# A change to a kernel

A Trainium2 kernel in Tile for eight cores. Each change is traced through the code before it is run; then its result is given, and at the end why.

## The inputs

From the reference program:

~~~python
D_MODEL = 2048
BATCH = 1
SEQ = 256
DEPTH = 1
MEM_LEN = 256
HEAD_DIM = 128
CONV_WIDTH = D_MODEL // 2
ATTN_WIDTH = D_MODEL - CONV_WIDTH
N_ATTN_HEADS = ATTN_WIDTH // HEAD_DIM
CONV_KERNEL = 31
MOBA_BLOCK = 256
MOBA_TOPK = 3
MOBA_Q_CHUNK = 16
N_XATTN_HEADS = 4
XATTN_HEAD_DIM = 128
XATTN_WIDTH = N_XATTN_HEADS * XATTN_HEAD_DIM
D_FF = 5632
ROPE_THETA = 10000.0
RMS_EPS = 1e-6
LN_EPS = 1e-5
FFN_RES_SCALE = 0.5
IN_PROJ_WIDTH = 2 * CONV_WIDTH + 3 * ATTN_WIDTH
NEG_INF = -1e30
kernel_name = 'hybrid_conformer_moba_macaron_layer'
_drawn_inputs = setup_float32
def setup_float32(seed: int = 0) -> dict:
    key = jax.random.key(0)
    ks = jax.random.split(key, 26)
    L = DEPTH
    def w(k, shape, fan_in):
        return jax.random.normal(k, shape, jnp.float32) * (fan_in ** -0.5)
    def gain(k, n):
        return 1.0 + 0.05 * jax.random.normal(k, (L, n), jnp.float32)
    def small(k, shape):
        return 0.02 * jax.random.normal(k, shape, jnp.float32)
    return {
        'x': jax.random.normal(ks[0], (BATCH, SEQ, D_MODEL), jnp.float32),
        'mem': jax.random.normal(ks[1], (BATCH, MEM_LEN, D_MODEL), jnp.float32),
        'ffn1_pre_g': gain(ks[2], D_MODEL),
        'ffn1_w_gu': w(ks[3], (L, D_MODEL, 2 * D_FF), D_MODEL),
        'ffn1_w_down': w(ks[4], (L, D_FF, D_MODEL), D_FF),
        'ffn1_post_g': gain(ks[5], D_MODEL),
        'mix_pre_g': gain(ks[6], D_MODEL),
        'w_in': w(ks[7], (L, D_MODEL, IN_PROJ_WIDTH), D_MODEL),
        'conv_w_dw': w(ks[8], (L, CONV_KERNEL, CONV_WIDTH), CONV_KERNEL),
        'conv_b_dw': small(ks[9], (L, CONV_WIDTH)),
        'conv_ln_g': gain(ks[10], CONV_WIDTH),
        'conv_ln_b': small(ks[11], (L, CONV_WIDTH)),
        'w_out': w(ks[12], (L, CONV_WIDTH + ATTN_WIDTH, D_MODEL), CONV_WIDTH + ATTN_WIDTH),
        'mix_post_g': gain(ks[13], D_MODEL),
        'xattn_pre_g': gain(ks[14], D_MODEL),
        'mem_g': gain(ks[15], D_MODEL),
        'xattn_w_q': w(ks[16], (L, D_MODEL, XATTN_WIDTH), D_MODEL),
        'xattn_w_kv': w(ks[17], (L, D_MODEL, 2 * XATTN_WIDTH), D_MODEL),
        'xattn_w_o': w(ks[18], (L, XATTN_WIDTH, D_MODEL), XATTN_WIDTH),
        'xattn_post_g': gain(ks[19], D_MODEL),
        'ffn2_pre_g': gain(ks[20], D_MODEL),
        'ffn2_w_gu': w(ks[21], (L, D_MODEL, 2 * D_FF), D_MODEL),
        'ffn2_w_down': w(ks[22], (L, D_FF, D_MODEL), D_FF),
        'ffn2_post_g': gain(ks[23], D_MODEL),
    }
def setup_float32(seed=0):
    import zlib
    import numpy as np
    out = dict(_drawn_inputs(seed))
    spreads = {}
    factors = {'conv_ln_b': 4.165, 'ffn2_pre_g': 2.994, 'ffn2_post_g': 4.301}
    for name, (base, spread) in spreads.items():
        noise = np.random.default_rng([zlib.crc32(name.encode()), seed]).standard_normal(out[name].shape)
        drawn = base * np.exp(spread * noise) if base else spread * noise
        out[name] = __import__('jax').numpy.asarray(drawn.astype(out[name].dtype))
    for name, factor in factors.items():
        out[name] = (out[name] * factor).astype(out[name].dtype)
    return out
def setup_inputs():
    return {k: jnp.asarray(v).astype(jnp.bfloat16) for k, v in setup_float32(0).items()}
~~~

## The kernel

This version passes the check below. Parts that the changes do not touch are left out, as marked.

~~~python
import numpy as np
import concourse.bass as bass
from concourse import mybir
from concourse.masks import make_identity
ALL = ("core_a", "core_b", "hbm")
P = 128
NCH = 16
FF = 704
BF = mybir.dt.bfloat16
F32 = mybir.dt.float32
AF = mybir.ActivationFunctionType
OP = mybir.AluOpType
AX = mybir.AxisListType
GROUPS = [list(range(8))]
WINDOW = 3
def input_shard_spec():
    return {
        "ffn1_w_down": (None, ALL, None),
        "ffn2_w_down": (None, ALL, None),
        "conv_w_dw": (None, None, ALL),
        "conv_b_dw": (None, ALL),
        "conv_ln_g": (None, ALL),
        "conv_ln_b": (None, ALL),
        "xattn_w_kv": (None, None, ALL),
    }
def _rope_tables():
    inv = 1.0 / (10000.0 ** (np.arange(0, 128, 2, dtype=np.float32) / np.float32(128)))
    ang = np.arange(256, dtype=np.float32)[:, None] * inv[None, :].astype(np.float32)
    c, s = np.cos(ang).T.astype(np.float32), np.sin(ang).T.astype(np.float32)
    t = np.zeros((128, 2, 256), np.float32)
    t[:64, 0], t[64:, 0] = c, c
    t[:64, 1], t[64:, 1] = s, -s
    return t
def kernel(tc, ins, outs):
    nc = tc.nc
    out = outs[0]
    PE, ACT, DVE, POOL, SP = nc.tensor, nc.scalar, nc.vector, nc.gpsimd, nc.sync
    pid = SP.partition_id()
    rope_dram = nc.inline_tensor(_rope_tables(), "rope_tables")
    SYNC = mybir.DependencyInfo(mybir.DependencyClass.Sync, mybir.DependencyReason.DATA)
    import contextlib
    with contextlib.ExitStack() as es:
        pool = es.enter_context(tc.sbuf_pool(name="per", bufs=1))
        tmp = es.enter_context(tc.sbuf_pool(name="tmp", bufs=1))
        pp = es.enter_context(tc.psum_pool(name="pp", bufs=1))
        def T(shape, dt, name, **k):
            return pool.tile(shape, dt, name=name, **k)
        def PS(shape, dt=F32, tag="big"):
            return pp.tile(shape, dt, name="ps_" + tag, tag=tag, bufs={"big": 6, "sm": 2}[tag])
# ... lines 50 to 52 left out
        def S(t, fn):
            plan.append((t, len(plan), fn))
        def run_plan():
            for _, _, fn in sorted(plan, key=lambda e: e[:2]):
                fn()
            plan.clear()
        def L(dst, src, window=WINDOW):
            d = SP.dma_start(out=dst, in_=src)
            if hold:
                tc.add_manual_dep(d.ins, hold.pop().ins.name, SYNC, reason="pace")
            if len(loads) >= window:
                tc.add_manual_dep(d.ins, loads[-window].ins.name, SYNC, reason="pace")
            loads.append(d)
        g1a = T([16, P], BF, "g1a")
        ACT.dma_start(out=g1a[:], in_=ins["ffn1_pre_g"][0].rearrange("(c p) -> c p", p=P))
        xT = T([P, NCH, 256], BF, "xT", tag="xT")
# ... lines 69 to 74 left out
        def gu_tiles(n):
            w = ins[f"ffn{n}_w_gu"][0].rearrange("k (two n) -> k two n", two=2)
            ts = []
            for c in range(NCH):
                t = T([P, 2, FF], BF, f"wgu_{n}_{c}", tag=f"wgu{c}")
                L(t[:], w[c * P:(c + 1) * P, :, bass.ds(pid * FF, FF)], WINDOW)
                ts.append(t)
            return ts
# ... lines 83 to 96 left out
        hT = T([P, 6, 256], BF, "hT")
# ... lines 98 to 108 left out
        wina = [T([P, 4, 3, P], BF, f"win{g}", tag=f"win{g}") for g in range(4)]
        def Lwin(ts, s0, s1):
            for g in range(4):
                for s in range(s0, s1):
                    L(ts[g][:, :, s - s0, :], win_d[g * 512:(g + 1) * 512, s, bass.ds(pid * P, P)].rearrange("(c p) n -> p c n", p=P), 4)
# ... lines 114 to 131 left out
        def Lxo(q):
            for s in range(2):
                L(wxo[q][:, s * 1024:(s + 1) * 1024], wxo_d[:, q, s * 1024:(s + 1) * 1024], 4)
# ... lines 135 to 141 left out
        ident = T([P, P], BF, "ident")
# ... lines 143 to 169 left out
        def bc_tok(g, n=16):
            return g.unsqueeze(2).broadcast_to([P, NCH, n])
        def bc_chunk(r):
            return r.unsqueeze(1).broadcast_to([P, NCH, 16])
        def rows_T(rows, g, dst, q, tag="sm"):
            pt = PS([P, 4, 256], BF, tag)
            for j in range(4):
                c = q * 4 + j
                for h in range(2):
                    PE.transpose(pt[:, j, h * P:(h + 1) * P], rows[h][:, c * P:(c + 1) * P], ident[:])
            for j in range(4):
                c = q * 4 + j
                if j % 2:
                    ACT.activation(dst[:, c, :], pt[:, j, :], AF.Copy, scale=g[:, c:c + 1])
                else:
                    DVE.tensor_scalar(dst[:, c, :], pt[:, j, :], g[:, c:c + 1], None, op0=OP.mult)
        def rows_rms(rows, rB, h, t):
            def squares():
                ss = tmp.tile([P, 2], F32, name="ss", bufs=2)
                for q in range(2):
                    s = slice(q * 1024, (q + 1) * 1024)
                    junk = tmp.tile([P, 1024], BF, name="junk", tag="gl_s", bufs=2)
# ... lines 192 to 195 left out
                st = tmp.tile([P, 1], F32, name="sst", bufs=2)
                DVE.tensor_tensor(st[:], ss[:, 0:1], ss[:, 1:2], op=OP.add)
                rs = tmp.tile([P, 1], F32, name="rs1", bufs=2)
                ACT.activation(rs[:], st[:], AF.Ln, bias=eps_r[:], scale=1.0 / 2048)
                ACT.activation(rs[:], rs[:], AF.Exp, scale=-0.5)
                dg = tmp.tile([P, P], F32, name="dgr", bufs=2)
                DVE.tensor_scalar(dg[:], ident[:], rs[:], None, op0=OP.mult)
                S_[h] = dg
            def spread():
                pr = PS([P, P], F32, "sm")
                PE.matmul(pr[:], lhsT=ones_f[:], rhs=S_[h][:], start=True, stop=True)
                DVE.tensor_copy(rB[:, h * P:(h + 1) * P], pr[:])
            S_ = [None, None]
            S(t, squares)
            S(t + 6, spread)
        def sigmoid(e, g):
            ACT.activation(e, g, AF.Exp, scale=-1.0)
            ACT.activation(e, e, AF.Ln, bias=1.0)
            ACT.activation(e, e, AF.Exp, scale=-1.0)
        class GateUp:
            def __init__(self, w, rhs, rB, h):
                self.w, self.rhs, self.rB, self.h = w, rhs, rB, h
                self.banks = [PS([P, 2, 2, P]) for _ in range(3)]
                self.started = set()
            def mm(self, j, c):
                r = self.banks[j // 2][:, j % 2]
                w = self.w
                if j < 5:
                    for u in range(2):
                        st = j // 2 not in self.started
                        self.started.add(j // 2)
                        PE.matmul(r[:, u, :], lhsT=w[c][:, u, j * P:(j + 1) * P], rhs=self.rhs(c), start=st, stop=(c == NCH - 1), skip_group_check=True)
                else:
                    assert 2 in self.started
                    for u in range(2):
                        PE.matmul(r[u * 64:(u + 1) * 64, 0, :], lhsT=w[c][:, u, 640:704], rhs=self.rhs(c), start=False, stop=(c == NCH - 1), skip_group_check=True, tile_position=(0, u * 64))
            def k_major(self, c):
                for j in (4, 0, 1, 2, 3):
                    self.mm(j, c)
            def m_major(self, c0, ts):
                for t, b in zip(ts, (2, 0, 1)):
                    def step(b=b):
                        for j in (2 * b, 2 * b + 1):
                            for c in range(0 if j == 5 else c0, NCH):
                                self.mm(j, c)
                        self.evac(b)
                    S(t, step)
            def evac(self, b):
                r = self.banks[b]
                gs = tmp.tile([P, 2, 2, P], F32, name="gl_s", tag="gl_s", bufs=2)
                gc = tmp.tile([P, 2, P], F32, name="gl_g", bufs=2)
                e = tmp.tile([P, 2, P], F32, name="gl_e", bufs=2)
                cols = slice(self.h * P, (self.h + 1) * P)
                hTb = hT[:, 2 * b:2 * b + 2, cols]
                rB = self.rB
                if b < 2:
                    DVE.tensor_tensor(gs[:].rearrange("p a b t -> p (a b) t"), r[:].rearrange("p a b t -> p (a b) t"), rB.unsqueeze(1).broadcast_to([P, 4, P]), op=OP.mult)
                    DVE.tensor_scalar(gc[:], gs[:, :, 0, :], -40.0, None, op0=OP.max)
                    sigmoid(e[:], gc[:])
                    flush()
                    DVE.tensor_tensor(gs[:, :, 1, :], gc[:], gs[:, :, 1, :], op=OP.mult)
                    fins.append(lambda: DVE.tensor_tensor(hTb, gs[:, :, 1, :], e[:], op=OP.mult))
                else:
                    DVE.tensor_tensor(gs[:, 0], r[:, 0], rB.unsqueeze(1).broadcast_to([P, 2, P]), op=OP.mult)
                    DVE.tensor_tensor(gs[:, 1, 0, :], r[:, 1, 0, :], rB, op=OP.mult)
                    DVE.tensor_scalar(gc[:, 0, :], gs[:, 0, 0, :], -40.0, None, op0=OP.max)
                    DVE.tensor_scalar(gc[64:128, 1, :], gs[0:64, 1, 0, :], -40.0, None, op0=OP.max)
                    sigmoid(e[:, 0, :], gc[:, 0, :])
                    sigmoid(e[64:128, 1, :], gc[64:128, 1, :])
                    flush()
                    DVE.tensor_tensor(gs[:, 0, 1, :], gc[:, 0, :], gs[:, 0, 1, :], op=OP.mult)
                    DVE.tensor_tensor(gs[64:128, 1, 1, :], gc[64:128, 1, :], gs[64:128, 1, 0, :], op=OP.mult)
                    def fin():
                        DVE.tensor_tensor(hTb[:, 0, :], gs[:, 0, 1, :], e[:, 0, :], op=OP.mult)
                        DVE.tensor_tensor(hTb[64:128, 1, :], gs[64:128, 1, 1, :], e[64:128, 1, :], op=OP.mult)
                    fins.append(fin)
        fins = []
        def flush():
            while fins:
                fins.pop(0)()
        Y = [None, None]
        def new_Y(h, nm):
            Y[h] = T([P, 8, NCH, 16], BF, f"Y{h}_{nm}", tag=f"Y{h}")
            return Y[h]
        evac_flip = [0]
        def evac_Y(y, m0, ps, on=None):
            o = y[:, :, m0:m0 + 4, :].rearrange("p s m t -> p m s t")
            i = ps[:].rearrange("p (m s t) -> p m s t", m=4, s=8)
            evac_flip[0] ^= 1
            if on == "dve" or on is None and evac_flip[0]:
                DVE.tensor_copy(o, i)
            else:
                ACT.copy(o, i)
        def down(w, hT, h, y, t, tag="big", on=None, t_last=None, order=(4, 5, 0, 1, 2, 3)):
            def group(q, ks):
                for j in range(4):
                    m = q * 4 + j
                    for k in ks:
                        PE.matmul(pd[q][:, j * P:(j + 1) * P], lhsT=w[k][:, m * P:(m + 1) * P], rhs=hT[:, k, h * P:(h + 1) * P],
                                  start=(j == 0 and k == order[0]), stop=(k == order[-1]), skip_group_check=True)
            pd = [None] * 4
            def early(q):
                pd[q] = PS([P, 512], F32, tag)
                group(q, order[:4])
            def late(q):
                group(q, order[4:])
                evac_Y(y(), q * 4, pd[q], on)
            def whole(q):
                pd[q] = PS([P, 512], F32, tag)
                group(q, order)
                evac_Y(y(), q * 4, pd[q], "dve" if t_last and q == 3 else on)
            S(t, lambda: early(0))
            S(t + 1.0, lambda: early(1))
            S(t + 2.1, lambda: late(0))
            S(t + 2.6, lambda: late(1))
            S(t + 3.2, lambda: whole(2))
            S(t_last or t + 4.8, lambda: whole(3))
        def reduce_scatter(h, y, nm):
            R = T([P, NCH, 16], BF, f"R{h}_{nm}", tag=f"R{h}")
            with tc.collective(replica_groups=GROUPS, shared_outs=[R[:].rearrange("p c t -> p (c t)")], shared_ins=[y[:].rearrange("p s c t -> p s (c t)")], sems=1, stream=f"s{h}") as cc:
                src, dst = y[:].rearrange("p s c t -> p s (c t)"), R[:].rearrange("p c t -> p (c t)")
                inc = cc.remote_dma_broadcast_einops(dst, src, remote_sem=cc.sems[0], reduce="R p S n -> S p n", op=OP.add)
                cc.wait_inc(cc.sems[0], inc, acquire=[dst], acquire_for_writing=[src])
            return R
        def all_gather(h, u, nm, rv=None):
            U = T([P, 8, NCH, 16], BF, f"U{h}_{nm}", tag=f"U{h}")
            dst, src = U[:].rearrange("p r c t -> p r (c t)"), u[:].rearrange("p c t -> p (c t)")
            if rv is None:
                with tc.collective(replica_groups=GROUPS, shared_outs=[dst], sems=1, stream=f"s{h}") as cc:
                    inc = cc.remote_dma_broadcast_einops(dst, src, remote_sem=cc.sems[0], repeat="R p n -> S p R n")
# ... lines 326 to 334 left out
        class Stats:
            def __init__(self, h):
                self.h = h
            def squares(self, v):
                self.sq = tmp.tile([P, NCH, 16], BF, name=f"st_sq{self.h}")
                sq_ins.append(ACT.activation(self.sq[:], v, AF.Square))
            def sums(self):
                self.ps = PS([P, 16], F32, "sm")
                for c in range(NCH):
                    PE.matmul(self.ps[:], lhsT=ones_d[:], rhs=self.sq[:, c, :], start=(c == 0), stop=(c == NCH - 1))
            def rsqrt(self):
                self.sums()
                r = tmp.tile([P, 16], F32, name=f"st_r{self.h}", bufs=2)
                ACT.activation(r[:], self.ps[:], AF.Ln, bias=eps_r[:])
                ACT.activation(r[:], r[:], AF.Exp, scale=-0.5)
                self.r = r
        def post_norm(y, gname, hprev, nm, h, t, done, pre=None):
            st = Stats(h)
            def first():
                st.squares(y())
                st.t1 = tmp.tile([P, NCH, 16], F32, name=f"pn_t1{h}", tag=f"wa{h}")
                DVE.tensor_tensor(st.t1[:], y(), bc_tok(GV[gname]), op=OP.mult)
            def last():
                hn = T([P, NCH, 16], F32, f"hres{h}_{nm}", tag=f"hres{h}_{'ab'[ord(nm) % 2]}")
                t2 = tmp.tile([P, NCH, 16], F32, name=f"pn_t2{h}", tag=f"wb{h}")
                DVE.tensor_tensor(t2[:], st.t1[:], bc_chunk(st.r[:]), op=OP.mult)
                DVE.tensor_tensor(hn[:], t2[:], hprev(), op=OP.add)
                u = None
                if pre is not None:
                    u = tmp.tile([P, NCH, 16], BF, name=f"pr_u{h}")
                    DVE.tensor_tensor(u[:], hn[:], bc_tok(GV[pre]), op=OP.mult)
                done(hn, u)
# ... lines 367 to 369 left out
        def pre_scale(v, h, t, done):
            st = Stats(h)
            S(t, lambda: st.squares(v()))
            S(t + 0.5, st.rsqrt)
            S(t + 0.9, lambda: done(st.r))
# ... lines 375 to 379 left out
        gA = GateUp(wgu1, lambda c: xT[:, c, 0:P], rBx[:, 0:P], 0)
        gB = GateUp(wgu1, lambda c: xT[:, c, P:256], rBx[:, P:256], 1)
        tk = 7.3
        def K(g, c):
            nonlocal tk
            S(tk, lambda: g.k_major(c))
            tk += 0.66
        nb = 0
        for c in range(12):
            K(gA, c)
            if c % 3 != 2:
                K(gB, nb)
                nb += 1
        for c in range(nb, 11):
            K(gB, c)
        gA.m_major(12, (23.6, 25.5, 26.6))
        gB.m_major(11, (27.7, 29.7, 37.5))
        S(30.5, flush)
        S(38.3, flush)
        gT = T([P, 8, NCH], F32, "gT")
        g2T = T([P, 64], F32, "g2T")
        GV = {v: gT[:, i, :] for i, v in enumerate(vecs)}
# ... lines 402 to 404 left out
        def gains():
            pst = PS([P, P], BF, "sm")
            PE.transpose(pst[:], g1[:], ident[:])
            DVE.tensor_copy(gT[:].rearrange("p a b -> p (a b)"), pst[:])
            for i in (1, 7):
                DVE.tensor_scalar(gT[:, i, :], gT[:, i, :], 0.5, None, op0=OP.mult)
            pst = PS([P, 64], BF, "sm")
            PE.transpose(pst[:], g2[:], ident[0:64, 0:64])
            DVE.tensor_copy(g2T[:], pst[:])
        S(17, gains)
        def diags():
            for k in range(31):
                DVE.tensor_scalar(diag[:, k, :], ident[:], g2T[:, 16 + k:17 + k], None, op0=OP.mult)
        S(18.5, diags)
        h0 = [T([P, NCH, 16], F32, f"h0_{h}", tag=f"hres{h}_a") for h in range(2)]
        def own_rows():
            pt = PS([P, NCH, 32], BF, "sm")
            for c in range(NCH):
                PE.transpose(pt[:, c, :], xo[:, c * P:(c + 1) * P], ident[0:32, 0:32])
            for h in range(2):
                DVE.tensor_copy(h0[h][:], pt[:, :, h * 16:(h + 1) * 16])
        S(38.7, own_rows)
        h1, h2, h3 = [None, None], [None, None], [None, None]
        U1, U2 = [None, None], [None, None]
        Rs = [None, None]
        uu, rr_ = [None, None], [None, None]
        def ffn_down(w, hT, h, t, tag, nm, t_last=None):
            S(t - 0.01, lambda: new_Y(h, nm))
            down(w, hT, h, lambda: Y[h], t, tag, "act" if tag == "sm" else None, t_last)
            def rs():
                Rs[h] = reduce_scatter(h, Y[h], nm)
            S(t_last + 0.5 if t_last else t + 6.6, rs)
        def into_mixer(h, t):
            def done(hn, u):
                h1[h], uu[h] = hn, u
            post_norm(lambda: Rs[h][:], "ffn1_post_g", lambda: h0[h][:], "1", h, t, done, "mix_pre_g")
            def ag(r):
                U1[h] = all_gather(h, uu[h], "m", r)
            pre_scale(lambda: h1[h][:], h, t + 2.0, ag)
        ffn_down(wd1, hT, 0, 31.0, "sm", "f1")
        ffn_down(wd1, hT, 1, 38.8, "big", "f1", 46.5)
        S(47.0, lambda: L(wd5[64:128, :], ins["ffn2_w_down"][0, 640:704, :]))
        into_mixer(0, 45.0)
        into_mixer(1, 59.4)
        ybuf = T([P, 30 + 256], BF, "ybuf")
# ... lines 450 to 455 left out
        MIX = ("wc0", "wc8", "glu", "wq0", "cv0", "cv1", "wq8", "co", "cs", "sh", "wq12", "rope", "sc", "sm", "n1", "sm2", "pT", "n2", "val", "wo1", "n3", "wo2", "rs")
        def mixer(h, t):
# ... lines 458 to 460 left out
            def ht(shape, dt, name, tag=None):
                c_[name] = tmp.tile(shape, dt, name=f"{name}{h}", tag=f"{tag or name}{h}")
                return c_[name]
            def win_conv(c0):
                if c0 == 0:
                    c_["psG"] = PS([P, 2, P])
                for c in range(c0, c0 + 8):
                    for s in (1, 0):
                        PE.matmul(c_["psG"][:, s, :], lhsT=winc[c // 4][:, c % 4, s, :], rhs=U1[h][0][:, :, c, :], start=(c == 0 and s == 1), stop=(c == NCH - 1), skip_group_check=True)
            def win_qkv(c0, n=8):
                if c0 == 0:
                    c_["psA"] = PS([P, 3, P])
                for c in range(c0, c0 + n):
                    for s in (0, 1, 2):
                        PE.matmul(c_["psA"][:, s, :], lhsT=wina[c // 4][:, c % 4, s, :], rhs=U1[h][0][:, :, c, :], start=(c == 0 and s == 0), stop=(c == NCH - 1), skip_group_check=True)
            def conv_glu():
                rB = U1[h][1]
                gs = ht([P, 2, P], F32, "cv_s", "wa")
                DVE.tensor_tensor(gs[:], c_["psG"][:], rB.unsqueeze(1).broadcast_to([P, 2, P]), op=OP.mult)
                gc = ht([P, P], F32, "cv_g")
                DVE.tensor_scalar(gc[:], gs[:, 1, :], -40.0, None, op0=OP.max)
                sigmoid(gc[:], gc[:])
                rr = ht([P, 2, P], F32, "rr", "wb")
                DVE.tensor_tensor(rr[:], rope[:, :, t0:t0 + P], rB.unsqueeze(1).broadcast_to([P, 2, P]), op=OP.mult)
                DVE.tensor_tensor(ybuf[:, 30 + t0:30 + t0 + P], gc[:], gs[:, 0, :], op=OP.mult)
            def conv(k0, k1):
                if k0 == 0:
                    c_["pc"] = PS([P, P])
                for k in range(k0, k1):
                    PE.matmul(c_["pc"][:], lhsT=diag[:, k, :], rhs=ybuf[:, t0 + k:t0 + k + P], start=(k == 0), stop=(k == 30))
            def roping():
                psA, rr = c_["psA"], c_["rr"]
                m1 = ht([P, 2, P], F32, "rp1", "wc")
                DVE.tensor_tensor(m1[:], psA[:, 0:2, :], rr[:, 0:1, :].broadcast_to([P, 2, P]), op=OP.mult)
                m2 = ht([P, 2, P], F32, "rp2")
                for a, b in ((0, 64), (64, 0)):
                    DVE.tensor_tensor(m2[a:a + 64], psA[b:b + 64, 0:2, :], rr[b:b + 64, 1:2, :].broadcast_to([64, 2, P]), op=OP.mult)
                DVE.tensor_tensor(qT[:, t0:t0 + P], m1[:, 0, :], m2[:, 0, :], op=OP.add)
                DVE.tensor_tensor(kT[:, t0:t0 + P], m1[:, 1, :], m2[:, 1, :], op=OP.add)
                DVE.tensor_tensor(ht([P, P], BF, "vT")[:], psA[:, 2, :], U1[h][1], op=OP.mult)
            def conv_out():
                yc = ht([P, 2, P], F32, "yc")
                ACT.activation(yc[:, 1, :], c_["pc"][:], AF.Square, bias=conv_b)
                ACT.activation(yc[:, 0, :], c_["pc"][:], AF.Identity, bias=conv_b)
            nk = (h + 1) * P
            def scores():
                c_["pS"] = PS([P, nk])
                PE.matmul(c_["pS"][:], lhsT=qT[:, t0:t0 + P], rhs=kT[:, 0:nk], start=True, stop=False, skip_group_check=True)
                PE.matmul(c_["pS"][:, t0:t0 + P], lhsT=ident[:], rhs=mask[:], start=False, stop=True, skip_group_check=True)
                c_["pv"] = PS([P, P], BF, "sm")
                PE.transpose(c_["pv"][:], c_["vT"][:], ident[:])
                ACT.copy(Vn[:, h, :], c_["pv"][:])
            def conv_stats():
                c_["pstat"] = PS([1, 256], F32)
                PE.matmul(c_["pstat"][:], lhsT=ones_f[:, 0:1], rhs=c_["yc"][:].rearrange("p a b -> p (a b)"), start=True, stop=True)
            def share_stats():
                stl = T([1, 256], F32, f"stl{h}")
                ACT.copy(stl[:], c_["pstat"][:])
                c_["ST"] = ST = T([8, 256], F32, f"ST{h}")
                with tc.collective(replica_groups=GROUPS, shared_outs=[ST[:]], sems=1, stream=f"s{h}") as cc:
                    inc = cc.remote_dma_broadcast_einops(ST[:], stl[:], remote_sem=cc.sems[0], repeat="R p n -> S (R p) n")
                    cc.wait_inc(cc.sems[0], inc, acquire=[ST[:]])
            def softmax():
                pS = c_["pS"]
                mx = ht([P, 1], F32, "mx")
                DVE.reduce_max(mx[:], pS[:], axis=AX.X)
                nb = ht([P, 1], F32, "nb")
                DVE.tensor_scalar(nb[:], mx[:], -scale, None, op0=OP.mult)
                ACT.activation(ht([P, nk], F32, "prb", "wb")[:], pS[:], AF.Exp, bias=nb[:], scale=scale, accum_out=ht([P, 1], F32, "sm_")[:])
            def softmax2():
                rc = ht([P, 1], F32, "rc")
                DVE.reciprocal(rc[:], c_["sm_"][:])
                DVE.tensor_scalar(ht([P, nk], BF, "pnb")[:], c_["prb"][:], rc[:], None, op0=OP.mult)
            def probs_T():
                c_["pT"] = pT = PS([P, 2, P], BF, "sm")
                for b in range(h + 1):
                    PE.transpose(pT[:, b, :], c_["pnb"][:, b * P:(b + 1) * P], ident[:])
                DVE.tensor_copy(ht([P, 2, P], BF, "pTs")[:, 0:h + 1, :], pT[:, 0:h + 1, :])
            def values():
                pO = PS([P, P])
                for b in range(h + 1):
                    PE.matmul(pO[:], lhsT=Vn[:, b, :], rhs=c_["pTs"][:, b, :], start=(b == 0), stop=(b == h))
                ACT.copy(mixT[h][:, 1, :], pO[:])
# ... lines 544 to 556 left out
            def norm2():
                xc, var = c_["lnxc"], c_["lnvar"]
                DVE.tensor_tensor(xc[:], xc[:], var[:], op=OP.mult)
                DVE.tensor_scalar(xc[:], xc[:], ln_b, -40.0, op0=OP.add, op1=OP.max)
                sigmoid(var[:], xc[:])
            def norm3():
                DVE.tensor_tensor(mixT[h][:, 0, :], c_["lnxc"][:], c_["lnvar"][:], op=OP.mult)
            pw = [None] * 4
            def wout(q, ss):
                if 1 in ss:
                    pw[q] = PS([P, 512])
                for s in ss:
                    for j in range(4):
                        m = q * 4 + j
                        PE.matmul(pw[q][:, j * P:(j + 1) * P], lhsT=wo[:, s, m * P:(m + 1) * P], rhs=mixT[h][:, s, :], start=(j == 0 and s == 1), stop=(s == 0), skip_group_check=True)
                if 0 in ss:
                    evac_Y(Y[h], q * 4, pw[q])
            def rs():
                Rs[h] = reduce_scatter(h, Y[h], "m")
            S(t["wc0"], lambda: win_conv(0))
            S(t["wc8"], lambda: win_conv(8))
            S(t["wq0"], lambda: win_qkv(0))
            S(t["glu"], conv_glu)
            S(t["cv0"], lambda: conv(0, 16))
            S(t["cv1"], lambda: conv(16, 31))
            S(t["wq8"], lambda: win_qkv(8, 4))
            S(t["co"], conv_out)
            S(t["cs"], conv_stats)
            S(t["sh"], share_stats)
            S(t["wq12"], lambda: win_qkv(12, 4))
            S(t["rope"], roping)
            S(t["sc"], scores)
            S(t["sm"], softmax)
            S(t["n1"], norm)
            S(t["sm2"], softmax2)
            S(t["pT"], probs_T)
            S(t["n2"], norm2)
            S(t["val"], values)
            S(t["wo1"] - 0.1, lambda: new_Y(h, "m"))
            for q in range(2):
                S(t["wo1"] + q * 0.2, lambda q=q: wout(q, (1,)))
            S(t["n3"], norm3)
            for q in range(2):
                S(t["wo2"] + q * 0.2, lambda q=q: wout(q, (0,)))
            for q in range(2, 4):
                S(t["wo2"] + 0.1 + q * 0.2, lambda q=q: wout(q, (1, 0)))
            S(t["rs"], rs)
        MT = T([P, 8, NCH, 32], BF, "MT", tag="xin")
        KV = T([P, 8, 256], BF, "KV")
        Vx = T([P, 2, 4, P], BF, "Vx")
        mT = T([P, NCH, 32], BF, "mT")
        def memory(t, tkv, tvt):
            c_ = {}
            def squares():
                c_["ss"] = ss = tmp.tile([32, 1], F32, name="mss")
                junk = tmp.tile([P, 1024], BF, name="junk", tag="gl_s", bufs=2)
                c_["sb"] = sb = tmp.tile([32, 1], F32, name="msb")
                ACT.activation(junk[0:32, :], mo[:, 0:1024], AF.Square, accum_out=ss[:])
                junk = tmp.tile([P, 1024], BF, name="junk", tag="gl_s", bufs=2)
                DVE.scalar_tensor_tensor(junk[0:32, :], mo[:, 1024:2048], 1.0, mo[:, 1024:2048], op0=OP.mult, op1=OP.mult, accum_out=sb[:])
                DVE.tensor_tensor(ss[:], ss[:], sb[:], op=OP.add)
                ACT.activation(ss[:], ss[:], AF.Ln, bias=eps_r[0:32, :], scale=1.0 / 2048)
                ACT.activation(ss[:], ss[:], AF.Exp, scale=-0.5)
                DVE.tensor_scalar(mo[:, 0:1024], mo[:, 0:1024], ss[:], None, op0=OP.mult)
                ACT.activation(mo[:, 1024:2048], mo[:, 1024:2048], AF.Copy, scale=ss[:])
            def turn():
                pt = PS([P, NCH, 32], BF, "sm")
                for c in range(NCH):
                    PE.transpose(pt[:, c, :], mo[:, c * P:(c + 1) * P], ident[0:32, 0:32])
                DVE.tensor_tensor(mT[:], pt[:], GV["mem_g"].unsqueeze(2).broadcast_to([P, NCH, 32]), op=OP.mult)
                dst, src = MT[:].rearrange("p r c t -> p r (c t)"), mT[:].rearrange("p c t -> p (c t)")
                with tc.collective(replica_groups=GROUPS, shared_outs=[dst], sems=1, stream="k") as cc:
                    inc = cc.remote_dma_broadcast_einops(dst, src, remote_sem=cc.sems[0], repeat="R p n -> S p R n")
                    cc.wait_inc(cc.sems[0], inc, acquire=[dst])
            def kv(c0, n):
                if c0 == 0:
                    c_["psk"] = PS([P, 256], F32)
                psk = c_["psk"]
                for c in range(c0, c0 + n):
                    PE.matmul(psk[:], lhsT=wkv[:, c, :], rhs=MT[:, :, c, :], start=(c == 0), stop=(c == NCH - 1))
                if c0 + n < NCH:
                    return
                kvo = T([P, 256], BF, "kvo")
                DVE.tensor_copy(kvo[:], psk[:])
                with tc.collective(replica_groups=GROUPS, shared_outs=[KV[:]], sems=1, stream="k") as cc:
                    inc = cc.remote_dma_broadcast_einops(KV[:], kvo[:], remote_sem=cc.sems[0], repeat="R p n -> S p R n")
                    cc.wait_inc(cc.sems[0], inc, acquire=[KV[:]])
            def vt():
                for mb in range(2):
                    pv = PS([P, 4, P], BF, "sm")
                    for a in range(4):
                        PE.transpose(pv[:, a, :], KV[:, 4 + a, mb * P:(mb + 1) * P], ident[:])
                    DVE.tensor_copy(Vx[:, mb], pv[:])
            S(t, squares)
            S(t + 31.6, turn)
            for t, c0, n in tkv:
                S(t, lambda c0=c0, n=n: kv(c0, n))
            S(tvt, vt)
        def xattn(h, t):
            c_ = {}
            def ht(shape, dt, name, tag=None):
                c_[name] = tmp.tile(shape, dt, name=f"{name}{h}", tag=f"{tag or name}{h}")
                return c_[name]
            def done(hn, u):
                h2[h], uu[h] = hn, u
            def setr(r):
                rr_[h] = r
            post_norm(lambda: Rs[h][:], "mix_post_g", lambda: h1[h][:], "2", h, t, done, "xattn_pre_g")
            pre_scale(lambda: h2[h][:], h, t + 1.9, setr)
            def queries(as_):
                if 0 in as_:
                    c_["pq"] = PS([P, 4, 16])
                for a in as_:
                    for c in range(NCH):
                        PE.matmul(c_["pq"][:, a, :], lhsT=wqt[c][:, a * P:(a + 1) * P], rhs=uu[h][:, c, :], start=(a == 0 and c == 0), stop=(c == NCH - 1), skip_group_check=True)
            def scores():
                q = ht([P, 4, 32], BF, "xq")
                DVE.memset(q[:], 0.0)
                DVE.tensor_tensor(q[:, :, 0:16], c_["pq"][:], rr_[h][:].unsqueeze(1).broadcast_to([P, 4, 16]), op=OP.mult)
                c_["pS"] = pS = PS([P, 256])
                for a in range(4):
                    PE.matmul(pS[a * 32:(a + 1) * 32, :], lhsT=q[:, a, :], rhs=KV[:, a, :], start=True, stop=True, tile_position=(0, a * 32), skip_group_check=True)
            def softmax():
                pS = c_["pS"]
                mx = ht([P, 1], F32, "xmx")
                DVE.reduce_max(mx[:], pS[:], axis=AX.X)
                nb = ht([P, 1], F32, "xnb")
                DVE.tensor_scalar(nb[:], mx[:], -scale, None, op0=OP.mult)
                pr = ht([P, 256], F32, "xpr", "wa")
                sm = ht([P, 1], F32, "xsm")
                ACT.activation(pr[:], pS[:], AF.Exp, bias=nb[:], scale=scale, accum_out=sm[:])
                rc = ht([P, 1], F32, "xrc")
                DVE.reciprocal(rc[:], sm[:])
                DVE.tensor_scalar(ht([P, 256], BF, "xpn")[:], pr[:], rc[:], None, op0=OP.mult)
            def probs_T():
                pT = PS([P, 2, P], BF, "sm")
                for b in range(2):
                    PE.transpose(pT[:, b, :], c_["xpn"][:, b * P:(b + 1) * P], ident[:])
                DVE.tensor_copy(ht([P, 2, P], BF, "xpTs")[:], pT[:])
            def values():
                pO = PS([P, 4, 16], F32, "sm")
                first = True
                for a in range(4):
                    for b in range(2):
                        PE.matmul(pO[:, a, :], lhsT=Vx[:, b, a, :], rhs=c_["xpTs"][:, b, a * 32:a * 32 + 16], start=first, stop=(b == 1), skip_group_check=True)
                        first = False
                DVE.tensor_copy(ht([P, 4, 16], BF, "xo_")[:], pO[:])
            def project():
                c_["py"] = py = PS([P, NCH, 16], F32)
                first = True
                for m in range(NCH):
                    for a in range(4):
                        PE.matmul(py[:, m, :], lhsT=wxo[a][:, m * P:(m + 1) * P], rhs=c_["xo_"][:, a, :], start=first, stop=(a == 3), skip_group_check=True)
                        first = False
            def done3(hn, u):
                h3[h], uu[h] = hn, u
            def ag(r):
                U2[h] = all_gather(h, uu[h], "f2", r)
            S(t + 2.0, lambda: queries((0, 1)))
            S(t + 2.7, lambda: queries((2, 3)))
            S(t + 4.2, scores)
            S(t + 5.0, softmax)
            S(t + 6.4, probs_T)
            S(t + 7.0, values)
            S(t + 7.5, project)
            post_norm(lambda: c_["py"][:], "xattn_post_g", lambda: h2[h][:], "3", h, t + 9.3, done3, "ffn2_pre_g")
# ... lines 723 to 727 left out
        def load_ffn2():
            hold.append(sq_ins[-1])
            wgu2.extend(gu_tiles(2))
            wd2.extend(dn_tiles(2))
        S(72.81, load_ffn2)
        xattn(1, 93.5)
        def ffn2_up(h, t):
            c_ = {}
            def start():
                U, rB = U2[h]
                g = c_["g"] = GateUp(wgu2, lambda c: U[:, :, c, :], rB, h)
                tail.mm, tail.evac = g.mm, g.evac
            tail = GateUp.__new__(GateUp)
            S(t - 0.01, start)
            for c in range(8):
                S(t + c * 0.66, lambda c=c: c_["g"].k_major(c))
            tail.m_major(8, (t + 5.3, t + 7.8, t + 10.0))
            S(t + 12.5, flush)
        of2 = T([P, 2, 2048], BF, "of2", tag="xin")
        def finish(h, t):
            c_ = {}
            def done(hn, u):
                c_["ub"] = ub = tmp.tile([P, NCH, 16], BF, name=f"pr_u{h}")
                DVE.tensor_copy(ub[:], hn[:])
            post_norm(lambda: Rs[h][:], "ffn2_post_g", lambda: h3[h][:], "4", h, t, done)
            def ag():
                c_["U"] = all_gather(h, c_["ub"], "fin")
            def back():
                c_["Uc"] = Uc = T([P, NCH, 8, 16], BF, f"Uc{h}", tag=f"Y{h}")
                DVE.tensor_copy(Uc[:], c_["U"][:].rearrange("p r c t -> p c r t"))
                of = of2[:, h, :]
                for q in range(4):
                    pt = PS([P, 4, P], BF, "sm")
                    for j in range(4):
                        PE.transpose(pt[:, j, :], Uc[:, q * 4 + j].rearrange("p r t -> p (r t)"), ident[:])
                    if q % 2:
                        ACT.copy(of[:, q * 512:(q + 1) * 512], pt[:].rearrange("p a b -> p (a b)"))
                    else:
                        DVE.tensor_copy(of[:, q * 512:(q + 1) * 512], pt[:].rearrange("p a b -> p (a b)"))
                SP.dma_start(out=out[0, h * P:(h + 1) * P, :], in_=of)
            S(t + 2.2, ag)
            S(t + 5.0, back)
        ffn2_up(0, 86.7)
        ffn_down(wd2, hT, 0, 100.0, "big", "f2")
        ffn2_up(1, 106.5)
        ffn_down(wd2, hT, 1, 120.0, "big", "f2")
        finish(0, 112.0)
        finish(1, 132.0)
# ... lines 776 to 778 left out
~~~

## The check

Each version is built for the chip and then run in the instruction-level simulator with its race detector on. The run must end, and the outputs must be finite and agree with the reference within bounds. A version can fail by a data race, a semaphore race, a deadlock, NaN or inf, wrong values, a read of memory that it has not written, or a refusal by the build. The simulator fills memory that was never written with NaN and refuses most reads of bytes that still belong to an earlier tile. Tile gives a tile its slot at its first write; tiles of one tag take their slots in the order in which the code first writes them, while other ready work may be reordered; a deadlock over slots is found when the kernel is built. The race detector takes semaphore waits and drains, with what follows from them, as order. Queue order serves between TensorE's matmuls and transposes, except in the row-tile case below; on another engine it does not order a compute instruction's write after an earlier compute instruction's read, whatever the distance. It also counts as data races, when nothing orders them, two engines on one PSUM bank and 32-partition quadrant, reads included; two matmuls from different row tiles of one tiling mode into one bank and quadrant; and two Pool instructions in which different Q7 cores both read or both write the same 16 partitions, the cores being counted from each operand's start partition. A wait on an engine's compute instruction covers its earlier compute instructions. Most reads of SBUF or PSUM bytes last written under another tensor's name are refused, padding included.

## Change 1, to the kernel above

~~~diff
--- before.py
+++ after.py
@@ -217,6 +217,7 @@
                 self.w, self.rhs, self.rB, self.h = w, rhs, rB, h
                 self.banks = [PS([P, 2, 2, P]) for _ in range(3)]
                 self.started = set()
+                self.fin = {}
             def mm(self, j, c):
                 r = self.banks[j // 2][:, j % 2]
                 w = self.w
@@ -232,14 +233,15 @@
             def k_major(self, c):
                 for j in (4, 0, 1, 2, 3):
                     self.mm(j, c)
-            def m_major(self, c0, ts):
-                for t, b in zip(ts, (2, 0, 1)):
-                    def step(b=b):
-                        for j in (2 * b, 2 * b + 1):
+            def m_major(self, c0, ts, t_end, dt=0.003):
+                for i, (t, b) in enumerate(zip(ts, (2, 0, 1))):
+                    for j in (2 * b, 2 * b + 1):
+                        def step(j=j):
                             for c in range(0 if j == 5 else c0, NCH):
                                 self.mm(j, c)
-                        self.evac(b)
-                    S(t, step)
+                        S(t + (j % 2) * dt / 3, step)
+                    S(t + dt, lambda b=b: self.evac(b))
+                    S(ts[i + 1] + dt + 0.001 if i < 2 else t_end, lambda b=b: self.fin[b]())
             def evac(self, b):
                 r = self.banks[b]
                 gs = tmp.tile([P, 2, 2, P], F32, name="gl_s", tag="gl_s", bufs=2)
@@ -252,9 +254,8 @@
                     DVE.tensor_tensor(gs[:].rearrange("p a b t -> p (a b) t"), r[:].rearrange("p a b t -> p (a b) t"), rB.unsqueeze(1).broadcast_to([P, 4, P]), op=OP.mult)
                     DVE.tensor_scalar(gc[:], gs[:, :, 0, :], -40.0, None, op0=OP.max)
                     sigmoid(e[:], gc[:])
-                    flush()
                     DVE.tensor_tensor(gs[:, :, 1, :], gc[:], gs[:, :, 1, :], op=OP.mult)
-                    fins.append(lambda: DVE.tensor_tensor(hTb, gs[:, :, 1, :], e[:], op=OP.mult))
+                    self.fin[b] = lambda: DVE.tensor_tensor(hTb, gs[:, :, 1, :], e[:], op=OP.mult)
                 else:
                     DVE.tensor_tensor(gs[:, 0], r[:, 0], rB.unsqueeze(1).broadcast_to([P, 2, P]), op=OP.mult)
                     DVE.tensor_tensor(gs[:, 1, 0, :], r[:, 1, 0, :], rB, op=OP.mult)
@@ -262,31 +263,24 @@
                     DVE.tensor_scalar(gc[64:128, 1, :], gs[0:64, 1, 0, :], -40.0, None, op0=OP.max)
                     sigmoid(e[:, 0, :], gc[:, 0, :])
                     sigmoid(e[64:128, 1, :], gc[64:128, 1, :])
-                    flush()
                     DVE.tensor_tensor(gs[:, 0, 1, :], gc[:, 0, :], gs[:, 0, 1, :], op=OP.mult)
                     DVE.tensor_tensor(gs[64:128, 1, 1, :], gc[64:128, 1, :], gs[64:128, 1, 0, :], op=OP.mult)
                     def fin():
                         DVE.tensor_tensor(hTb[:, 0, :], gs[:, 0, 1, :], e[:, 0, :], op=OP.mult)
                         DVE.tensor_tensor(hTb[64:128, 1, :], gs[64:128, 1, 1, :], e[64:128, 1, :], op=OP.mult)
-                    fins.append(fin)
-        fins = []
-        def flush():
-            while fins:
-                fins.pop(0)()
+                    self.fin[b] = fin
         Y = [None, None]
         def new_Y(h, nm):
             Y[h] = T([P, 8, NCH, 16], BF, f"Y{h}_{nm}", tag=f"Y{h}")
             return Y[h]
-        evac_flip = [0]
         def evac_Y(y, m0, ps, on=None):
             o = y[:, :, m0:m0 + 4, :].rearrange("p s m t -> p m s t")
             i = ps[:].rearrange("p (m s t) -> p m s t", m=4, s=8)
-            evac_flip[0] ^= 1
-            if on == "dve" or on is None and evac_flip[0]:
+            if on == "dve" or on is None and m0 % 8 == 0:
                 DVE.tensor_copy(o, i)
             else:
                 ACT.copy(o, i)
-        def down(w, hT, h, y, t, tag="big", on=None, t_last=None, order=(4, 5, 0, 1, 2, 3)):
+        def down(w, hT, h, y, t, nm, tag="big", on=None, t_last=None, order=(4, 5, 0, 1, 2, 3)):
             def group(q, ks):
                 for j in range(4):
                     m = q * 4 + j
@@ -295,21 +289,25 @@
                                   start=(j == 0 and k == order[0]), stop=(k == order[-1]), skip_group_check=True)
             pd = [None] * 4
             def early(q):
+                if q == 0:
+                    new_Y(h, nm)
                 pd[q] = PS([P, 512], F32, tag)
                 group(q, order[:4])
-            def late(q):
-                group(q, order[4:])
-                evac_Y(y(), q * 4, pd[q], on)
             def whole(q):
                 pd[q] = PS([P, 512], F32, tag)
                 group(q, order)
+            def ev(q):
                 evac_Y(y(), q * 4, pd[q], "dve" if t_last and q == 3 else on)
             S(t, lambda: early(0))
             S(t + 1.0, lambda: early(1))
-            S(t + 2.1, lambda: late(0))
-            S(t + 2.6, lambda: late(1))
+            S(t + 2.1, lambda: group(0, order[4:]))
+            S(t + 2.101, lambda: ev(0))
+            S(t + 2.6, lambda: group(1, order[4:]))
+            S(t + 2.601, lambda: ev(1))
             S(t + 3.2, lambda: whole(2))
+            S(t + 3.201, lambda: ev(2))
             S(t_last or t + 4.8, lambda: whole(3))
+            S((t_last or t + 4.8) + 0.001, lambda: ev(3))
         def reduce_scatter(h, y, nm):
             R = T([P, NCH, 16], BF, f"R{h}_{nm}", tag=f"R{h}")
             with tc.collective(replica_groups=GROUPS, shared_outs=[R[:].rearrange("p c t -> p (c t)")], shared_ins=[y[:].rearrange("p s c t -> p s (c t)")], sems=1, stream=f"s{h}") as cc:
@@ -392,10 +390,8 @@
                 nb += 1
         for c in range(nb, 11):
             K(gB, c)
-        gA.m_major(12, (23.6, 25.5, 26.6))
-        gB.m_major(11, (27.7, 29.7, 37.5))
-        S(30.5, flush)
-        S(38.3, flush)
+        gA.m_major(12, (23.6, 25.5, 26.6), 30.5)
+        gB.m_major(11, (27.7, 29.7, 37.5), 38.3)
         gT = T([P, 8, NCH], F32, "gT")
         g2T = T([P, 64], F32, "g2T")
         GV = {v: gT[:, i, :] for i, v in enumerate(vecs)}
@@ -429,8 +425,7 @@
         Rs = [None, None]
         uu, rr_ = [None, None], [None, None]
         def ffn_down(w, hT, h, t, tag, nm, t_last=None):
-            S(t - 0.01, lambda: new_Y(h, nm))
-            down(w, hT, h, lambda: Y[h], t, tag, "act" if tag == "sm" else None, t_last)
+            down(w, hT, h, lambda: Y[h], t, nm, tag, "act" if tag == "sm" else None, t_last)
             def rs():
                 Rs[h] = reduce_scatter(h, Y[h], nm)
             S(t_last + 0.5 if t_last else t + 6.6, rs)
@@ -482,7 +477,8 @@
                 sigmoid(gc[:], gc[:])
                 rr = ht([P, 2, P], F32, "rr", "wb")
                 DVE.tensor_tensor(rr[:], rope[:, :, t0:t0 + P], rB.unsqueeze(1).broadcast_to([P, 2, P]), op=OP.mult)
-                DVE.tensor_tensor(ybuf[:, 30 + t0:30 + t0 + P], gc[:], gs[:, 0, :], op=OP.mult)
+            def conv_in():
+                DVE.tensor_tensor(ybuf[:, 30 + t0:30 + t0 + P], c_["cv_g"][:], c_["cv_s"][:, 0, :], op=OP.mult)
             def conv(k0, k1):
                 if k0 == 0:
                     c_["pc"] = PS([P, P])
@@ -507,6 +503,7 @@
                 c_["pS"] = PS([P, nk])
                 PE.matmul(c_["pS"][:], lhsT=qT[:, t0:t0 + P], rhs=kT[:, 0:nk], start=True, stop=False, skip_group_check=True)
                 PE.matmul(c_["pS"][:, t0:t0 + P], lhsT=ident[:], rhs=mask[:], start=False, stop=True, skip_group_check=True)
+            def turn_v():
                 c_["pv"] = PS([P, P], BF, "sm")
                 PE.transpose(c_["pv"][:], c_["vT"][:], ident[:])
                 ACT.copy(Vn[:, h, :], c_["pv"][:])
@@ -564,19 +561,20 @@
             pw = [None] * 4
             def wout(q, ss):
                 if 1 in ss:
+                    if q == 0:
+                        new_Y(h, "m")
                     pw[q] = PS([P, 512])
                 for s in ss:
                     for j in range(4):
                         m = q * 4 + j
                         PE.matmul(pw[q][:, j * P:(j + 1) * P], lhsT=wo[:, s, m * P:(m + 1) * P], rhs=mixT[h][:, s, :], start=(j == 0 and s == 1), stop=(s == 0), skip_group_check=True)
-                if 0 in ss:
-                    evac_Y(Y[h], q * 4, pw[q])
             def rs():
                 Rs[h] = reduce_scatter(h, Y[h], "m")
             S(t["wc0"], lambda: win_conv(0))
             S(t["wc8"], lambda: win_conv(8))
             S(t["wq0"], lambda: win_qkv(0))
             S(t["glu"], conv_glu)
+            S(t["glu"] + 0.001, conv_in)
             S(t["cv0"], lambda: conv(0, 16))
             S(t["cv1"], lambda: conv(16, 31))
             S(t["wq8"], lambda: win_qkv(8, 4))
@@ -586,20 +584,22 @@
             S(t["wq12"], lambda: win_qkv(12, 4))
             S(t["rope"], roping)
             S(t["sc"], scores)
+            S(t["sc"] + 0.001, turn_v)
             S(t["sm"], softmax)
             S(t["n1"], norm)
             S(t["sm2"], softmax2)
             S(t["pT"], probs_T)
             S(t["n2"], norm2)
             S(t["val"], values)
-            S(t["wo1"] - 0.1, lambda: new_Y(h, "m"))
             for q in range(2):
                 S(t["wo1"] + q * 0.2, lambda q=q: wout(q, (1,)))
             S(t["n3"], norm3)
             for q in range(2):
                 S(t["wo2"] + q * 0.2, lambda q=q: wout(q, (0,)))
+                S(t["wo2"] + q * 0.2 + 0.01, lambda q=q: evac_Y(Y[h], q * 4, pw[q]))
             for q in range(2, 4):
                 S(t["wo2"] + 0.1 + q * 0.2, lambda q=q: wout(q, (1, 0)))
+                S(t["wo2"] + 0.1 + q * 0.2 + 0.01, lambda q=q: evac_Y(Y[h], q * 4, pw[q]))
             S(t["rs"], rs)
         MT = T([P, 8, NCH, 32], BF, "MT", tag="xin")
         KV = T([P, 8, 256], BF, "KV")
@@ -634,8 +634,8 @@
                 psk = c_["psk"]
                 for c in range(c0, c0 + n):
                     PE.matmul(psk[:], lhsT=wkv[:, c, :], rhs=MT[:, :, c, :], start=(c == 0), stop=(c == NCH - 1))
-                if c0 + n < NCH:
-                    return
+            def kv_out():
+                psk = c_["psk"]
                 kvo = T([P, 256], BF, "kvo")
                 DVE.tensor_copy(kvo[:], psk[:])
                 with tc.collective(replica_groups=GROUPS, shared_outs=[KV[:]], sems=1, stream="k") as cc:
@@ -651,6 +651,7 @@
             S(t + 31.6, turn)
             for t, c0, n in tkv:
                 S(t, lambda c0=c0, n=n: kv(c0, n))
+            S(t + 0.001, kv_out)
             S(tvt, vt)
         def xattn(h, t):
             c_ = {}
@@ -666,12 +667,12 @@
             def queries(as_):
                 if 0 in as_:
                     c_["pq"] = PS([P, 4, 16])
+                    DVE.memset(ht([P, 4, 32], BF, "xq")[:], 0.0)
                 for a in as_:
                     for c in range(NCH):
                         PE.matmul(c_["pq"][:, a, :], lhsT=wqt[c][:, a * P:(a + 1) * P], rhs=uu[h][:, c, :], start=(a == 0 and c == 0), stop=(c == NCH - 1), skip_group_check=True)
             def scores():
-                q = ht([P, 4, 32], BF, "xq")
-                DVE.memset(q[:], 0.0)
+                q = c_["xq"]
                 DVE.tensor_tensor(q[:, :, 0:16], c_["pq"][:], rr_[h][:].unsqueeze(1).broadcast_to([P, 4, 16]), op=OP.mult)
                 c_["pS"] = pS = PS([P, 256])
                 for a in range(4):
@@ -685,9 +686,10 @@
                 pr = ht([P, 256], F32, "xpr", "wa")
                 sm = ht([P, 1], F32, "xsm")
                 ACT.activation(pr[:], pS[:], AF.Exp, bias=nb[:], scale=scale, accum_out=sm[:])
+            def softmax2():
                 rc = ht([P, 1], F32, "xrc")
-                DVE.reciprocal(rc[:], sm[:])
-                DVE.tensor_scalar(ht([P, 256], BF, "xpn")[:], pr[:], rc[:], None, op0=OP.mult)
+                DVE.reciprocal(rc[:], c_["xsm"][:])
+                DVE.tensor_scalar(ht([P, 256], BF, "xpn")[:], c_["xpr"][:], rc[:], None, op0=OP.mult)
             def probs_T():
                 pT = PS([P, 2, P], BF, "sm")
                 for b in range(2):
@@ -716,6 +718,7 @@
             S(t + 2.7, lambda: queries((2, 3)))
             S(t + 4.2, scores)
             S(t + 5.0, softmax)
+            S(t + 5.001, softmax2)
             S(t + 6.4, probs_T)
             S(t + 7.0, values)
             S(t + 7.5, project)
@@ -736,13 +739,16 @@
             def start():
                 U, rB = U2[h]
                 g = c_["g"] = GateUp(wgu2, lambda c: U[:, :, c, :], rB, h)
-                tail.mm, tail.evac = g.mm, g.evac
+                tail.mm, tail.evac, g.fin = g.mm, g.evac, tail.fin
             tail = GateUp.__new__(GateUp)
-            S(t - 0.01, start)
+            tail.fin = {}
+            def km(c):
+                if c == 0:
+                    start()
+                c_["g"].k_major(c)
             for c in range(8):
-                S(t + c * 0.66, lambda c=c: c_["g"].k_major(c))
-            tail.m_major(8, (t + 5.3, t + 7.8, t + 10.0))
-            S(t + 12.5, flush)
+                S(t + c * 0.66, lambda c=c: km(c))
+            tail.m_major(8, (t + 5.3, t + 7.8, t + 10.0), t + 12.5)
         of2 = T([P, 2, 2048], BF, "of2", tag="xin")
         def finish(h, t):
             c_ = {}
@@ -755,18 +761,23 @@
             def back():
                 c_["Uc"] = Uc = T([P, NCH, 8, 16], BF, f"Uc{h}", tag=f"Y{h}")
                 DVE.tensor_copy(Uc[:], c_["U"][:].rearrange("p r c t -> p c r t"))
-                of = of2[:, h, :]
-                for q in range(4):
-                    pt = PS([P, 4, P], BF, "sm")
-                    for j in range(4):
-                        PE.transpose(pt[:, j, :], Uc[:, q * 4 + j].rearrange("p r t -> p (r t)"), ident[:])
-                    if q % 2:
-                        ACT.copy(of[:, q * 512:(q + 1) * 512], pt[:].rearrange("p a b -> p (a b)"))
-                    else:
-                        DVE.tensor_copy(of[:, q * 512:(q + 1) * 512], pt[:].rearrange("p a b -> p (a b)"))
-                SP.dma_start(out=out[0, h * P:(h + 1) * P, :], in_=of)
+            def turn(q):
+                c_[q] = pt = PS([P, 4, P], BF, "sm")
+                for j in range(4):
+                    PE.transpose(pt[:, j, :], c_["Uc"][:, q * 4 + j].rearrange("p r t -> p (r t)"), ident[:])
+            def put(q):
+                of, pt = of2[:, h, :], c_[q]
+                if q % 2:
+                    ACT.copy(of[:, q * 512:(q + 1) * 512], pt[:].rearrange("p a b -> p (a b)"))
+                else:
+                    DVE.tensor_copy(of[:, q * 512:(q + 1) * 512], pt[:].rearrange("p a b -> p (a b)"))
+                if q == 3:
+                    SP.dma_start(out=out[0, h * P:(h + 1) * P, :], in_=of)
             S(t + 2.2, ag)
             S(t + 5.0, back)
+            for q in range(4):
+                S(t + 5.01 + q * 0.01, lambda q=q: turn(q))
+                S(t + 5.011 + q * 0.01, lambda q=q: put(q))
         ffn2_up(0, 86.7)
         ffn_down(wd2, hT, 0, 100.0, "big", "f2")
         ffn2_up(1, 106.5)
~~~

### Trace

1. The hunks, in order.
- `GateUp.__init__` gains `self.fin = {}`. `m_major` makes one plan entry per `j`, then `evac`, then `fin[b]`; it takes `t_end`. Touches "big" PSUM banks, `gl_s`/`gl_g`/`gl_e` (2 slots each), `hT`.
- `evac` stores its last multiply in `self.fin[b]`; `flush`, `fins` and `evac_flip` are removed; `evac_Y` picks its engine by `m0 % 8`.
- `down` takes `nm`, calls `new_Y` in `early(0)`, and splits evacuation into `ev(q)`.
- `gA`/`gB` get ends 30.5 and 38.3; `ffn_down` follows the new signature.
- `conv_in`, `turn_v`, `kv_out`, `softmax2` and the `evac_Y` of `wout` become own entries. `new_Y(h, "m")` moves into `wout(0, (1,))`.
- `xq` memset moves to `queries`.
- `ffn2_up`: `start` moves into `km(0)`; `tail.fin` is shared with `g`.
- `finish`: `back` splits into `back`, `turn(q)`, `put(q)`.

2. `m_major` matmuls. For `gA`, b=2: j=4 at 23.6 runs c=12..15, j=5 at 23.601 runs c=0..15, `evac(2)` is at 23.603. Does j=5 still find its bank started? `assert 2 in self.started` holds, since `k_major` begins with j=4, whose first matmul has `start=True`. The Trainium skill's PSUM page says a start clears the bits of the whole 2 KiB bank on the quadrants written, so later columns with `start=False` overwrite first and then add. Only one start per bank remains. `step(j=j)` and `lambda b=b` bind early; no late-binding fault.

3. Fin times for `gA`: fin(2) at 25.5+0.004=25.504, fin(0) at 26.604, fin(1) at 30.5. For `gB`: fin(2) 29.704, fin(0) 37.504, fin(1) 38.3. Each follows its evac (23.603, 25.503, 26.603; 27.703, 29.703, 37.503), so the key exists. Do readers of `hT` come later in the code? `ffn_down(wd1, hT, 0, 31.0...)` starts after 30.5, and half 1 at 38.8 starts after 38.3. No column of `hT` is read before its write is recorded.

4. Slots of `gl_s` and `gl_e`, two each. Over the evacs: A2 slot 0, A0 slot 1, A1 slot 0 (A2's fin is at 25.504, earlier), B2 slot 1 (A0's fin is at 26.604). Then B0, first written at 29.703, needs A1's slot, but A1's fin now stands at 30.5, later in the code. Before, the `flush()` inside B2's evac emitted it first. Is this a deadlock?

5. B0's first write waits for A1's release, which waits for A1's fin: `hTb = gs[:, :, 1, :] * e`. That fin reads A1's `gs` and `e`, both written in A1's evac at 26.603, and writes `hT[:, 2:4, 0:128]`, which no earlier instruction reads. By its operands it depends on nothing of B0, and it is no first write of a `gl_s`, `gl_g` or `gl_e` tile. First writes of one tag are kept in code order; other ready work may move, so the DVE multiply of A1 can go ahead of B0's blocked write. By their operands the waits form a chain, not a cycle: B0 waits for fin A1, which waits for evac A1. `gl_g` is free after evac A1's own multiply. It costs overlap at most. B1 at 37.503 takes B2's slot, freed by the fin at 29.704.

6. `junk` shares `gl_s`; the times of `rows_rms` and `memory` are in left-out lines. Wherever a junk tile falls, no fin reads one, so holders of `gl_s` always finish on their own data. No cycle arises there.

7. `ffn2_up`. h=0: evacs 92.003, 94.503, 96.703; fins 94.504, 96.704, 99.2; `down` at 100.0. h=1: evacs 111.803, 114.303, 116.503; last fin 119.0; `down` at 120.0. Does `tail.fin[b]` see what `g.evac` stores? `g.evac` is bound to g and writes `self.fin`, which `g.fin = tail.fin` makes the same dict. `tail` has no `started`, but `tail.mm` is g's method. `start` runs in `km(0)` before the first `k_major`, and later than the old `t - 0.01`, so `U2[h]` is no less ready.

8. `down`. Positional call `down(w, hT, h, lambda: Y[h], t, nm, tag, on, t_last)` matches the signature. `new_Y` runs at t, the first `ev` at t+2.101, after `group(0, order[4:])` at t+2.1. Half 0: tag "sm", two slots: q0, q1 held from 31.0 and 32.0, evacuated at 33.101 and 33.601, then q2 at 34.2 and q3 at 35.8. Reduce-scatter at 37.6 follows `ev(3)` at 35.801; half 1: 46.501 against 47.0. All of `Y` is written.

9. `evac_Y`: `m0` is 0, 4, 8, 12, so DVE, ACT, DVE, ACT. Both engines may read PSUM and write SBUF; each read is a separate tile, which occupies a separate bank, so the two engines need not meet in one.

10. Mixer. `conv_in` reads `c_["cv_g"]` and `c_["cv_s"]`, the keys `ht` stores by name; tags `cv_g` and `wa` are not reallocated between glu and glu+0.001. `ybuf` must be written before `cv0`; the times of `MIX` are left out, but the named sequence puts `glu` before `cv0`. `turn_v` writes `Vn` ahead of `val`. For `wout`, the last evac is at wo2+0.71, after its matmuls at wo2+0.7; `rs` comes last in `MIX`, its exact time left out. `Y[h]` is rebound at wo1, before any evac uses it.

11. `kv_out` runs at the last `tkv` time plus 0.001; that list is left out. With its final entry ending at c=16, `psk` is complete there and `kvo` and the collective are as before.

12. `xq`: memset at t+2.0, values into columns 0:16 at t+4.2 under the same tile `c_["xq"]`; columns 16:32 stay zero and are read by the matmul as written. `softmax2` reads `c_["xsm"]` and `c_["xpr"]`, both filled by the `ACT.activation` in `softmax`; the next `wa` user, `pn_t1`, comes at t+9.3.

13. `finish`: `back` at t+5.0 writes `Uc`; `turn(q)` at 5.01..5.04 and `put(q)` 0.001 later each. The store sits in `put(3)`, when columns 0..2047 of that half are written. `c_[q]` uses integer keys, clashing with none.

14. No buffer grows, so space is unchanged. The riskiest new access is A1's fin at 30.5 after B0's evac at 29.703; it closes by its operands, `gs[:, :, 1, :]` and `e[:]` of its own evac, which let it run before B0 gets the slot. Remaining doubt rests on that reordering and on the left-out times. The forecast is a pass.

Verdict before the run: it passes the check (chance of passing: 83 in 100).

### Result

The version deadlocked.

~~~text
concourse.bass_interp.DeadlockException: Deadlock detected!
Tile gl_s_846 (needed by I-849, InstTensorTensor from kernel.py::254) is waiting for a slot of tag 'gl_s' (without tag= or offset=, a tile's tag is its name) of pool 'tmp' (bufs=2); all of that tag's slots are held by gl_s_759, gl_s_811.
Tile wxoA_211 (needed by I-220, InstDMACopy from kernel.py::60) is waiting for a slot of tag 'xT' of pool 'per' (bufs=1); all of that tag's slots are held by xT_108.
If the tiles on a line above must be live at the same time, raise bufs= for their tag or give some of them another tag.
Core 0, ins I-224, InstDMACopy from kernel.py::60 deadlocked waiting for instruction I-220, InstDMACopy from kernel.py::60 to complete in instruction I-224
Core 0, ins I-225, InstDMACopy from kernel.py::60 deadlocked waiting for instruction I-221, InstDMACopy from kernel.py::60 to complete in instruction I-225
Core 0, ins I-233, InstDMACopy from kernel.py::60 deadlocked waiting for instruction I-229, InstDMACopy from kernels/ti
~~~

## Trying a fix

The message's first line names tag 'gl_s'. Counting tiles and instructions from one evac to the next gives 52 (9 of A1's evac, 1 fin, 42 matmuls of B2), then 35 (15 and 20): gl_s_759 is A1's, gl_s_811 B2's and gl_s_846 B0's. B0's first write stands at 29.703, but both holders' last readers come later: B2's fin at 29.704, A1's at 30.5. Step 5 let A1's fin overtake; the run shows that DVE multiply did not. The old flush() in B2's evac emitted it; the change's end 30.5 delays it. The 'xT' line and Core 0's loads are likely consequences; the rest is cut. One slot must be released before B0's write: A1's fin belongs just after B2's evac (27.703). Other printed gl_s and gl_e turns already satisfy this.

~~~diff
--- before.py
+++ after.py
@@ -391,5 +391,5 @@
         for c in range(nb, 11):
             K(gB, c)
-        gA.m_major(12, (23.6, 25.5, 26.6), 30.5)
+        gA.m_major(12, (23.6, 25.5, 26.6), 27.704)
         gB.m_major(11, (27.7, 29.7, 37.5), 38.3)
         gT = T([P, 8, NCH], F32, "gT")
~~~

At 27.704 A1's fin follows its own evac (26.603) and B2's (27.703), and precedes B0's (29.703), so one gl_s and one gl_e slot come free. B1 at 37.503 takes what B2's fin released at 29.704. Space is unchanged and hT half 0 is complete before 31.0. B0's fin still moved from 30.5 to 37.504; the left-out time of memory's junk tiles, and of rs, leave some doubt. A pass is likely. Chance of passing: 85 in 100.

The patched version passed the check.

The pass confirms that moving A1's fin to 27.704 suffices; the patched version was not run on a chip. The patch cures the fault for the check. It gives up only the delay of A1's fin to 30.5 and keeps the split entries. B0's fin at 37.504 also passed. No other printed place needs mending. The forecast's doubt about junk and `rs` rests on left-out times.

## Why change 1 failed

The deciding rule is a count. `gl_s` has `bufs=2`, Tile gives a slot at the first write, and each evac's tile is held until its deferred fin has read it. Where DVE issues in the written order, as under this kernel's `tc.manual_schedule`, at most one earlier tile may still have its fin to come in the code at each first write of the tag. The run decides that the fins were not brought forward here.

Before the change, each evac flushed the pending fin before storing its own, so one at most was pending when the next evac began.

On a chip. The build stops while the instructions are being ordered, so no program exists and nothing reaches a chip.

The trace in hindsight. Step 4 found the place: "needs A1's slot, but A1's fin now stands at 30.5, later in the code". It overlooked that B2's fin, listed in step 3 at 29.704, also follows B0's evac at 29.703, so both slots were held.

Step 5 then closed the question with "the DVE multiply of A1 can go ahead of B0's blocked write". The stated rule is only that other ready work may be reordered. The step concluded from an acyclic data chain that the order would be found, and did not ask whether DVE's order is fixed.

Listing each `gl_s` first write against its fin would have shown the break: every earlier evac meets at most one pending fin, as in the passing kernel, while B0 meets two with two slots. Step 6 carries the same error with "holders of `gl_s` always finish on their own data", and step 14 repeats it by naming the same access as closed "by its operands". Apart from the deadlock, step 9's order of engines holds only where `on` is None; the first FFN's half 0 passes "act", and its half 1 forces "dve" at q=3.

To carry over. When a change moves a tile's last reader later, count at each first write of its tag the tiles whose last reader is still to be emitted. If they fill `bufs`, do not close the deadlock question on the hope that Tile will move those readers forward.
